# A change to a kernel

A Trainium2 kernel in raw Bass. Each change is traced through the code before it is run; then its result is given, and at the end why.

## The inputs

From the reference program:

~~~python
D_MODEL = 1024
BATCH = 1
SEQ = 512
DEPTH = 2
N_EVEN = (DEPTH + 1) // 2
N_ODD = DEPTH // 2
POOL_WINDOWS = (2, 4, 8, 16)
POOL_GROUPS = 4
POOL_WIDTH = D_MODEL // 2
POOL_GDIM = POOL_WIDTH // POOL_GROUPS
SGU_GROUPS = 4
SGU_WIDTH = D_MODEL // 2
SGU_GDIM = SGU_WIDTH // SGU_GROUPS
SGU_CHUNK = 128
EVEN_IN = POOL_WIDTH + 2 * SGU_WIDTH
EVEN_MIX = POOL_WIDTH + SGU_WIDTH
NSA_HEADS = 8
NSA_KV_GROUPS = 2
NSA_HPG = NSA_HEADS // NSA_KV_GROUPS
NSA_HEAD_DIM = 64
NSA_WIDTH = NSA_HEADS * NSA_HEAD_DIM
NSA_KV_WIDTH = NSA_KV_GROUPS * NSA_HEAD_DIM
CMP_BLOCK = 32
CMP_STRIDE = 16
CMP_HIDDEN = 128
SEL_BLOCK = 64
SEL_TOPK = 16
WINDOW = 512
Q_BLOCK = 128
FORCE_SCORE = 1.0e4
ROPE_THETA = 500000.0
ROPE_DIM = NSA_HEAD_DIM // 4
RET_HEADS = 4
RET_HEAD_DIM = 128
RET_WIDTH = RET_HEADS * RET_HEAD_DIM
RET_CHUNK = 128
RET_THETA = 10000.0
ODD_IN = NSA_WIDTH + 6 * NSA_KV_WIDTH + 3 * NSA_HEADS + 4 * RET_WIDTH
ODD_MIX = NSA_WIDTH + RET_WIDTH
NEG_INF = -1.0e30
SEG = 128
def setup_inputs(seed=0):
    out = dict(first_inputs(seed))
    for name, value in second_inputs(seed + 1).items():
        if name != "x":
            out[name + "_2"] = value
    return out
def setup_inputs(seed=0):
    import zlib
    import numpy as np
    out = dict(_drawn_inputs(seed))
    spreads = {}
    factors = {'ev_sgu_ln_b': 4.5,
     'od_cmp_k_pos': 8.0,
     'attn_norm_2': 3.878,
     'out_norm_dil_2': 5.611,
     'out_norm_fox_2': 5.974,
     'ffn_norm_2': 7.216,
     'b_router_group_2': 8.0,
     'b_router_expert_2': 8.0,
     'final_norm_2': 2.728}
    for name, (base, spread) in spreads.items():
        noise = np.random.default_rng([zlib.crc32(name.encode()), seed]).standard_normal(out[name].shape)
        drawn = base * np.exp(spread * noise) if base else spread * noise
        out[name] = __import__('jax').numpy.asarray(drawn.astype(out[name].dtype))
    for name, factor in factors.items():
        out[name] = (out[name] * factor).astype(out[name].dtype)
    return out
~~~

## The kernel

This version passes the check below. Parts that the changes do not touch are left out, as marked.

~~~python
import numpy as np
from contextlib import ExitStack
import concourse.bass as bass
from concourse import mybir
fp32 = mybir.dt.float32
fp32r = mybir.dt.float32r
bf16 = mybir.dt.bfloat16
i32 = mybir.dt.int32
ALU = mybir.AluOpType
ACT = mybir.ActivationFunctionType
AX = mybir.AxisListType
P = 128
D = 1024
T = 512
MT = T // P
KT = D // P
# ... lines 17 to 21 left out
DH = 64
# ... lines 23 to 27 left out
HB = 64
# ... lines 29 to 40 left out
    def __init__(self, eng, sem, base=0):
        self.eng, self.sem, self.n = eng, sem, base
    def add(self, ins):
        ins.then_inc(self.sem, 1)
        self.n = self.n + 1
    def wait(self):
        self.eng.wait_ge(self.sem, self.n)
def program(nc, a, out):
# ... lines 49 to 52 left out
    with ctx:
        def sb(name, shape, dt=fp32):
            return ctx.enter_context(nc.sbuf_tensor(name, shape, dt))
        def sem(name):
            return ctx.enter_context(nc.semaphore(name))
# ... lines 58 to 60 left out
        OPS = nc.alloc_sbuf_tensor_at("OPS", [P, 2 * KT, T], fp32, offset=OPS_AT)
# ... lines 62 to 64 left out
        HT = OPS[:, 0:KT]
        HTH, HTL = OPS_R[:, 0:KT], OPS_R[:, KT:2 * KT]
        BIAS = OPS[:, KT:KT + NH]
        X = sb("X", [P, MT, D])
        Y = sb("Y", [P, MT, D])
        Z = sb("Z", [P, MT * OD])
        ST_AT = -(-nc.sbuf_base // 32) * 32
        sb("st_area", [P, 2112])
        ST = nc.alloc_sbuf_tensor_at("ST", [P, 2112], fp32, offset=ST_AT)
        ST_R = nc.alloc_sbuf_tensor_at("ST_R", [P, 2112], fp32r, offset=ST_AT)
        WK = sb("WK", [P, 3072])
# ... lines 76 to 78 left out
        SIL = WK[:, 0:1536].rearrange("p (s n) -> p s n", s=3)
        RAW = WK[:, 2048:3072].rearrange("p (s n) -> p s n", s=2)
        GP = sb("GP", [P, 2, D])
        STG = sb("STG", [P, 1056])
        ident = sb("ident", [P, P])
# ... lines 84 to 89 left out
        gains = sb("gains", [P, 7, KT])
        stat = sb("stat", [P, 64])
        PB = ctx.enter_context(nc.psum_tensor("PB", [P, 8, 512], fp32))
        s_const = sem("const_loaded")
        s_upper = sem("triangle_loaded")
        s_gains = sem("gains_loaded")
# ... lines 96 to 121 left out
        def split_to(eng, name, n):
            for c in range(split_done[name], min(n, len(chunks))):
                if chunks[c]["words"]:
                    split_chunk(eng, name, c)
            split_done[name] = max(n, split_done[name])
        def wait_split(eng, n, it=0):
            eng.wait_ge(s_wlo, it * 3 + chunks[n]["splits"])
        def parts(n):
            o, w = (n % 3) * WR, chunks[n]["words"]
            return RING_R[:, o + HW:o + HW + w], RING_R[:, o:o + w]
# ... lines 132 to 142 left out
        class Sig:
            def __init__(self, name, total):
                if name not in shared:
                    shared[name] = [sem(name), 0]
                self.sem, self.base = shared[name]
                shared[name][1] += total
            def at(self, v):
                return self.sem, v + self.base
        class Norm:
# ... lines 152 to 165 left out
            def squares(self, act, m):
                if self.src_by_tile:
                    act.wait_ge(self.ready[0][m], 16)
                else:
                    act.wait_ge(self.ready[0], self.ready[1](m))
                for i, (c0, c1) in enumerate(self.parts):
                    nc.scalar.activation(SIL[:, 0:2, :].rearrange("p a b -> p (a b)")[:, 0:c1 - c0],
                                         self.src[:, m, c0:c1], ACT.Square,
                                         accum_out=stat[:, 8 * i + m:8 * i + m + 1]).then_inc(self.sq.sem, 1)
                    act.wait_ge(*self.sq.at(m * len(self.parts) + i + 1))
                    nc.scalar.activation(stat[:, 16 + 8 * i + m:17 + 8 * i + m], stat[:, 8 * i + m:8 * i + m + 1],
                                         ACT.Sqrt, bias=stat[:, 60:61], scale=1.0 / (c1 - c0)).then_inc(self.stats.sem, 1)
            def scale(self, act, m):
                if self.deferred:
                    return
                for i, (c0, c1) in enumerate(self.parts):
                    act.wait_ge(*self.rec.at(m * len(self.parts) + i + 1))
                    nc.scalar.activation(Y[:, m, c0:c1], self.src[:, m, c0:c1], ACT.Copy,
                                         scale=stat[:, 32 + 8 * i + m:33 + 8 * i + m]).then_inc(self.xn.sem, 1)
# ... lines 185 to 192 left out
            def rows_scaled(self, dve, m):
                dve.wait_ge(*self.rec.at(m + 1))
                turned = lambda x: x.rearrange("q (p k) -> q p k", k=KT)
                nc.vector.scalar_tensor_tensor(Y[:, m, :].rearrange("q (k p) -> q p k", k=KT), turned(self.src[:, m, :]),
                                               stat[:, 32 + m:33 + m], turned(self.rows), ALU.mult, ALU.mult
                                               ).then_inc(self.xn.sem, 1)
# ... lines 199 to 204 left out
            def evac(self, dve, m):
                for hf in range(2):
                    u = 2 * m + hf
                    dve.wait_ge(*self.tr.at(u + 1))
                    dst = RAW[:, hf, :].rearrange("p (a b) -> p a b", a=4) if self.split else self.place(HT, u)
                    done = (self.raw if self.split else self.ht).sem
                    if self.split and m:
                        dve.wait_ge(*self.ht.at(u - 1))
                    src = PB[:, u % 4, :].rearrange("p (a b) -> p a b", a=4)
                    if self.gain is None:
                        nc.vector.tensor_copy(dst, src).then_inc(done, 1)
                    else:
                        g = gains[:, self.gain, 4 * hf:4 * hf + 4].unsqueeze(2).to_broadcast([P, 4, P])
                        nc.vector.tensor_tensor(dst, src, g, ALU.mult).then_inc(done, 1)
# ... lines 219 to 223 left out
            def turn(self, pe, m):
                if self.deferred and self.src_by_tile:
                    pe.wait_ge(self.ready[0][m], 16)
                elif self.normed and not self.deferred:
                    pe.wait_ge(*self.xn.at((m + 1) * len(self.parts)))
                else:
                    pe.wait_ge(self.ready[0], self.ready[1](m))
                for hf in range(2):
                    u = 2 * m + hf
                    if u >= 4:
                        pe.wait_ge(*(self.raw if self.split else self.ht).at(u - 3))
                    for k in range(4):
                        t = nc.tensor.transpose(PB[:, u % 4, k * P:(k + 1) * P],
                                                (self.src if self.deferred else Y)[:, m, (4 * hf + k) * P:(4 * hf + k + 1) * P], ident[:])
                    t.then_inc(self.tr.sem, 1)
            def ready_tile(self, m):
                return self.ht.at(2 * (m + 1))
        class Proj:
# ... lines 242 to 266 left out
            def bank(self, u):
# ... lines 268 to 306 left out
            def take(self, eng, name, after=None, before=None):
                for j, (c0, c1) in enumerate(self.cols):
# ... lines 309 to 311 left out
                    for m in range(MT):
# ... lines 313 to 317 left out
                        dst, src = self.dst[:, m, c0:c1], self.bank(u)[:, 0:c1 - c0]
                        if j == self.paired:
                            dst = dst.rearrange("p (c a d) -> p a c d", a=2, d=DH)
# ... lines 321 to 324 left out
            def take_steps(self, eng, name, steps):
                last = len(self.cols) - 1
                for j, (c0, c1) in enumerate(self.cols):
# ... lines 328 to 331 left out
                    for m in range(MT):
# ... lines 333 to 336 left out
                        if e == name:
                            eng.wait_ge(*self.mm.at((MT + 1) * j + m + 2))
                            dst, src = self.dst[:, m, c0:c1], self.bank(u)[:, 0:c1 - c0]
                            if j == self.paired:
                                dst = dst.rearrange("p (c a d) -> p a c d", a=2, d=DH)
# ... lines 342 to 349 left out
        class Down:
# ... lines 351 to 423 left out
            def split_hidden(self, eng, name, j):
                f, o = self.ffn, 2 * (j % 4)
                z = Z[:, 2 * j * 512:(2 * j + 2) * 512].rearrange("p (a t) -> p a t", a=2)
                if name == "act":
                    eng.wait_ge(*f.hid.at(3 + 2 * j + 2))
                    eng.wait_ge(*(f.rows01.at(1) if j == 0 else f.um.at(FT) if j < 4 else self.free.at(j - 3)))
                    nc.scalar.activation(HTH[:, o:o + 2, :], z, ACT.Copy).then_inc(self.xhi.sem, 1)
# ... lines 431 to 440 left out
            def squares(self, act, m):
                act.wait_ge(*self.mm.at(m + 1))
                nc.scalar.activation(SIL[:, 0:2, :], PB[:, 2 * m:2 * m + 2, :], ACT.Square,
                                     accum_out=stat[:, m:m + 1]).then_inc(self.sq.sem, 1)
                act.wait_ge(*self.sq.at(m + 1))
                nc.scalar.activation(stat[:, 48 + m:49 + m], stat[:, m:m + 1], ACT.Sqrt,
                                     bias=stat[:, 60:61], scale=1.0 / D).then_inc(self.st.sem, 1)
            def added(self, dve, m):
                if self.gain_row is None:
                    dve.wait_ge(*self.mm.at(m + 1))
                    nc.vector.tensor_tensor(X[:, m, :], PB[:, 2 * m:2 * m + 2, :].rearrange("p a b -> p (a b)"),
                                            X[:, m, :], ALU.add).then_inc(self.xr.sem, 1)
                    return
                dve.wait_ge(*self.st.at(m + 1))
                nc.vector.reciprocal(stat[:, 52 + m:53 + m], stat[:, 48 + m:49 + m]).then_inc(self.rec.sem, 1)
                dve.wait_ge(*self.rec.at(m + 1))
# ... lines 457 to 460 left out
                nc.vector.tensor_tensor(X[:, m, :], Y[:, m, :], X[:, m, :], ALU.add).then_inc(self.xr.sem, 1)
            def act(self, act, norm):
# ... lines 463 to 478 left out
                norm.squares(act, 0)
                self.squares(act, 1)
                norm.scale(act, 0)
                norm.squares(act, 1)
                self.squares(act, 2)
                norm.scale(act, 1)
                norm.high(act, 0)
                norm.squares(act, 2)
# ... lines 487 to 492 stand in the diff
                norm.high(act, 3)
            def dve(self, dve, norm):
# ... lines 495 to 518 left out
                norm.evac(dve, 0)
                self.added(dve, 2)
                norm.low(dve, 0)
                norm.reciprocals(dve, 2)
                norm.evac(dve, 1)
                norm.low(dve, 1)
# ... lines 525 to 530 stand in the diff
            def rows_act(self, act, norm):
                self.splits(act, "act")
                for m in range(MT):
                    norm.squares(act, m)
# ... lines 535 to 553 left out
            def turns(self, norm):
                def first(pe):
                    pe.wait_ge(*self.xr.at(3))
                return {(0, 0, 0): first, (0, 0, 1): lambda pe: norm.turn(pe, 2), (0, 0, 2): lambda pe: norm.turn(pe, 3)}
            def ready(self):
                return self.xr.sem, lambda m: self.xr.base + m + 1
        BANK = (4, 6, 0)
        class GateUp:
# ... lines 562 to 576 left out
            def all_tiles(self, eng, tile, done=0):
                for k in range(done, 3 if done else 0):
                    tile(0, k)
                with eng.Fori(1 if done else 0, FT // 3) as it:
                    for k in range(3):
                        tile(it, k)
                for k in range(FT - FT // 3 * 3):
                    tile(FT // 3, k)
            def pe(self, pe, down):
# ... lines 586 to 603 stand in the diff
                    pe.wait_ge(*self.hid.at(it * 3 + (k + 1)))
                    w = [x.rearrange("p (t k n) -> p t k n", t=2, k=KT) for x in parts(n)]
                    for t in range(2):
                        for kk in range(KT):
                            x = products(k, t, kk, w, slice(0, T))
                            if last and (t, kk) == (1, 1):
# ... lines 610 to 616 stand in the diff
                    act.wait_ge(*self.gm.at(it * 3 + (k + 1)))
                    act.wait_ge(*self.hid.at(it * 3 + (k + 1)))
                    nc.scalar.activation(SIL[:, k, :], PB[:, BANK[k], :], ACT.Silu).then_inc(self.sl.sem, 1)
                    split_chunk(act, "act", self.n0 + k + 2, it)
                self.all_tiles(act, tile)
                split_done["act"] = self.n0 + FT + 2
            def dve(self, dve, down):
# ... lines 624 to 626 left out
                def tile(it, k):
# ... lines 628 to 631 left out
                    dve.wait_ge(*self.um.at(it * 3 + (k + 1)))
# ... lines 633 to 718 left out
            def at(*calls):
                def go(pe):
                    for f, g in calls:
                        f(pe, g)
                return go
# ... lines 724 to 744 left out
            def at(*calls):
                return lambda: [f(g) for f, g in calls]
# ... lines 747 to 867 left out
        def angles_dve(dve, ch):
            dve.wait_ge(s_od, 16 * 11)
            ang, kk, t1 = [SIL[:, i, 0:MT * 72] for i in range(3)]
# ... lines 871 to 1069 left out
        def cmp_turn(pe, i):
# ... lines 1071 to 1076 left out
            for g in range(2):
                for m in range(MT):
                    rows = Zo[:, m, base + g * DH:base + (g + 1) * DH]
# ... lines 1080 to 1129 left out
            def at(*calls):
                def go(pe):
                    for f, x in calls:
                        f(pe, x)
                return go
# ... lines 1135 to 1407 left out
        def rows_scaled(eng, u, a):
            c, i, r = NSA[u]
            p = PRn[u % 2][:, a, 0:width(u)]
            g = 12 * a + 3 * c + 1 + r
            return eng.tensor_scalar(p, p, nosc[:, u % 4, a:a + 1], gate_s[:, i, g:g + 1], ALU.mult, ALU.mult)
        def nsa_pool(pool):
            for u in range(NU):
                pool.wait_ge(*a_r.at(u + 1))
                if width(u) <= 2 * P:
                    rows_scaled(nc.gpsimd, u, 0).then_inc(a_n1.sem, 1)
                rows_scaled(nc.gpsimd, u, 1).then_inc(a_n1.sem, 1)
                if u in (2, 4):
# ... lines 1420 to 1422 left out
                    nc.gpsimd.tensor_tensor(p, p, cden[:, a, :].unsqueeze(2).to_broadcast([P, 16, NQ]), ALU.mult).then_inc(a_cr, 1)
# ... lines 1424 to 1437 left out
        T_SETS = [(KA_, kdT, 1.0), (QA_, qdT, 0.125), (KF_, kfT, 1.0), (QF_, qfT, 0.125)]
# ... lines 1439 to 1455 left out
        q_te = {"act": sem("two_T_act"), "dve": sem("two_T_dve")}
        lfT, ltT = STG[0:NH, 0:512], STG[0:NH, 512:1024]
# ... lines 1458 to 1464 stand in the diff
        p_2 = Proj("in2", n5, a["w_in_2"][0], FP_, Z2, alt, order=[1, 0, 2, 4, 3, 5], banks=4)
        def forget_split_act():
            nc.scalar.wait_ge(s_2, 16 * 3)
            nc.scalar.wait_ge(b_dr, 16)
            nc.scalar.activation(fp_h, fp_raw, ACT.Copy).then_inc(g_w, 1)
        def forget_split_dve():
            nc.vector.wait_ge(g_w, 1)
            nc.vector.tensor_tensor(fp_l, fp_raw, fp_h.bitcast(fp32), ALU.subtract).then_inc(g_w, 1)
        def forget_pe(pe):
            pe.wait_ge(g_w, 2)
# ... lines 1475 to 1482 left out
        def rstd_diagonals(pool):
            for m in range(MT):
                pool.wait_ge(*n5.rec.at(m + 1))
# ... lines 1486 to 1503 left out
        def turn_take(s):
            def go(eng):
                base, dst, scale = T_SETS[s]
                act = eng is nc.scalar
                for c in ((0, 2) if act else (1, 3)):
                    eng.wait_ge(q_mm2, 4 * s + c + 1)
                    if act:
                        nc.scalar.activation(dst[c], PB[:, c, :], ACT.Copy, scale=scale).then_inc(q_te["act"], 1)
                    else:
                        nc.vector.tensor_scalar(dst[c], PB[:, c, :], scale, None, ALU.mult).then_inc(q_te["dve"], 1)
# ... lines 1514 to 1758 left out
        def load_sums(sp, half):
            if half == 0:
                sp.wait_ge(g_dr, 16)
            else:
                sp.wait_ge(g_ck, 16)
                sp.wait_ge(*t_mx.at(NU2))
            src = bass.AP(c_dram.tensor, half * 4 * T, [[0, P], [T, 4], [1, T]])
            sp.dma_start(Y[:, :, half * 512:(half + 1) * 512], src).then_inc(g_ck, 16)
        d_2 = Down("out2", KT, a["w_out_2"][0], None, lambda eng, k: eng.wait_ge(*t_yl.at(k + 1)))
        chunks[d_2.n0 + 1]["done"] = t_half, MT
        n6 = Norm("n6", X, d_2.ready(), [(0, D)], rows=GP[:, 0, :], split=False)
        def out2_pe(pe):
# ... lines 1771 to 1779 left out
            def chunk_ready(j):
                wait_split(pe, d_2.n0 + j)
                pe.wait_ge(*t_yl.at(2 * j + 2))
            for j in range(2):
                chunk_ready(j)
                for m in range(MT):
# ... lines 1786 to 1790 left out
                    t = tile(j, m, j == 0, j == 1)
                    if j == 1:
# ... lines 1793 to 1811 stand in the diff
                return nc.vector.scalar_tensor_tensor(X[:, m, :], src, stat[:, 40 + 4 * f + m:41 + 4 * f + m], X[:, m, :],
                                                      ALU.mult, ALU.add)
            def dil_added(m):
                dve.wait_ge(t_half, m + 1)
                dve.wait_ge(*t_rs.at(1))
                half(0, m).then_inc(t_hx, 1)
            def added(m):
                dve.wait_ge(*d_2.mm.at(m + 1))
                dve.wait_ge(*t_rs.at(2))
                dve.wait_ge(t_hx, m + 1)
                half(1, m).then_inc(d_2.xr.sem, 1)
            dil_added(0)
            dil_added(1)
            dil_added(2)
# ... lines 1826 to 1851 stand in the diff
        io64, pair128, io7, iob, pidx = Zr(NE), Zr(NPAIR), Zr(7), Zr(NO), Zr(1)
        n_io = o_[0] - o_io
        lg = Zr(MT * 36).rearrange("p (m n) -> p m n", m=MT)
        L = lambda n: Zr(MT * n).rearrange("p (m n) -> p m n", m=MT)
        gm, g_oh, g_t, g_s, g1 = L(1), L(4), L(4), L(4), L(1)
# ... lines 1857 to 1868 left out
        idxv = Zr(NPAIR)
        outi = sb("slot_rows", [P, NPAIR], i32)
        cnt7 = Zr(7 * NE).rearrange("p (e j) -> p e j", j=7)
        bex = Zr(NO * NE).rearrange("p (b e) -> p b e", e=NE)
        bexs = Zr(NO)
        widx = sb("weight_rows", [P, NO], i32)
# ... lines 1875 to 1880 stand in the diff
        q_rk = sem("router_rank_mm")
        q_oh = sem("router_onehot")
        q_id = sem("router_index_mm")
        q_done = sem("router_done")
        q_out = sem("slot_rows_ready")
        s_h2 = sem("h2_rows_stored")
# ... lines 1887 to 1902 stand in the diff
            for j in range(MT - 1):
                t = nc.tensor.matmul(PB[:, 5, (j + 1) * NE:MT * NE], ones[:],
# ... lines 1905 to 1907 left out
            for n in range(2 * MT):
                if n % MT == 0:
# ... lines 1910 to 1925 stand in the diff
            def ts(o, x, s1, s2, op0, op1=None):
                ch.wait()
                ch.add(nc.vector.tensor_scalar(o, x, s1, s2, op0, op1) if op1 is not None
                       else nc.vector.tensor_scalar(o, x, s1, None, op0))
            def red(o, x, op):
                ch.wait()
                ch.add(nc.vector.tensor_reduce(o, x, AX.X, op))
            def first_max(oh, x, mx_, n, tmp):
                tt(oh, x, bc(mx_, n), ALU.is_equal)
                tt(tmp, oh, pri[:, 0:n].unsqueeze(1).to_broadcast([P, MT, n]), ALU.mult)
                red(pm, tmp, ALU.max)
                tt(oh, tmp, bc(pm, n), ALU.is_equal)
# ... lines 1938 to 1944 stand in the diff
            tt(grouped(t32), grouped(lg[:, :, 4:36]), each_expert(g_oh), ALU.mult)
            red(sel, t32.rearrange("p m (g e) -> p m e g", g=NG), ALU.add)
# ... lines 1947 to 1996 left out
            nc.vector.tensor_tensor(ohb.rearrange("p (k m) n -> p k m n", k=2), ohb.rearrange("p (k m) n -> p k m n", k=2),
                                    tokid.unsqueeze(1).unsqueeze(3).to_broadcast([P, 2, MT, NPAIR]), ALU.mult).then_inc(q_oh, 1)
# ... lines 1999 to 2031 left out
        m_z = sem("rows_cleared")
# ... lines 2033 to 2046 left out
        def moe_fill(sp):
            for i in range(NPAIR):
                sp.dma_start(slot_dram[i * P:(i + 1) * P, :].rearrange("p (k n) -> p k n", n=P),
                             ones[:].unsqueeze(1).to_broadcast([P, KT, P])).then_inc(m_fill, 16)
        def load_down(eng, s):
            for b in range(2):
                rows = slice((2 * pair_of[s] + b) * P, (2 * pair_of[s] + b + 1) * P)
                eng.dma_start(moe_d[s % 2][:, b].rearrange("p j n -> p (j n)"), w_rows[2][rows, :]
                              ).then_inc(m_wd[s % 2], 16)
        def moe_sync(sp):
            def load_gate_up(p):
                for b in range(2):
                    rows = slice((2 * p + b) * P, (2 * p + b + 1) * P)
                    for t in range(2):
                        sp.dma_start(moe_gu[p % 2][:, b, t].rearrange("p k n -> p (k n)"), w_rows[t][rows, :]
                                     ).then_inc(m_w[p % 2], 16)
            n = len(chunks)
            for c in range(n - 3, n):
                s, v = chunks[c]["done"]
# ... lines 2066 to 2072 stand in the diff
            for p in range(2, NE // 2):
                sp.wait_ge(m_gu, step_of[p - 2] + 1)
                load_gate_up(p)
# ... lines 2076 to 2082 stand in the diff
                if s >= 2:
                    pool.wait_ge(m_t, 2 * (s - 1))
                nc.gpsimd.indirect_dma_start(
                    Xg[:, s % 2, :], None, h2_dram[:, :],
                    bass.IndirectOffsetOnAxis(ap=idxi[:, pair_of[s]:pair_of[s] + 1], axis=0),
# ... lines 2088 to 2105 left out
            def store(s):
                pool.wait_ge(m_od, 2 * s + 2)
                nc.gpsimd.indirect_dma_start(
                    slot_dram[:, :], bass.IndirectOffsetOnAxis(ap=outi[:, pair_of[s]:pair_of[s] + 1], axis=0),
                    Ob[s % 2], None, bounds_check=NB * HB - 1, oob_is_err=False).then_inc(m_st[s % 2], 16)
# ... lines 2111 to 2125 left out
        def moe_pe(pe):
# ... lines 2127 to 2150 left out
            def down(s):
# ... lines 2152 to 2236 left out
        def last_dve(dve):
# ... lines 2238 to 2245 left out
            def normed(m):
                dve.wait_ge(*l_st.at(m + 1))
                nc.vector.reciprocal(stat[:, 32 + m:33 + m], stat[:, 16 + m:17 + m]).then_inc(l_r.sem, 1)
# ... lines 2249 to 2256 left out
        def last_act(act):
            nc.scalar.activation(stat[:, 62:63], stat[:, 60:61], ACT.Sqrt)
            for m in range(MT):
                act.wait_ge(*l_a.at(2 * (m + 1)))
                nc.scalar.activation(SIL[:, 0:2, :].rearrange("p a b -> p (a b)"), X[:, m, :], ACT.Square,
                                     accum_out=stat[:, m:m + 1]).then_inc(l_sq.sem, 1)
                act.wait_ge(*l_sq.at(m + 1))
                nc.scalar.activation(stat[:, 16 + m:17 + m], stat[:, m:m + 1], ACT.Sqrt, bias=stat[:, 60:61],
                                     scale=1.0 / D).then_inc(l_st.sem, 1)
# ... lines 2266 to 2269 left out
        def _(sp):
            sp.wait_ge(s_init, 1)
            sp.dma_start(ident[:], a["c_ident"]).then_inc(s_const, 16)
            x_v = a["x"][0].rearrange("(m p) n -> p m n", p=P)
            sp.dma_start(X[:, 0, :], x_v[:, 0, :]).then_inc(s_x[0], 16)
            load_chunk(sp, 0)
            sp.dma_start(X[:, 1, :], x_v[:, 1, :]).then_inc(s_x[1], 16)
            sp.dma_start(X[:, 2, :], x_v[:, 2, :]).then_inc(s_x[2], 16)
            sp.dma_start(X[:, 3, :], x_v[:, 3, :]).then_inc(s_x[3], 16)
# ... lines 2279 to 2288 left out
            for m in range(MT):
                sp.wait_ge(*l_y.at(m + 1))
                sp.dma_start(out_v[:, m, :], Y[:, m, :]).then_inc(s_out, 16)
            sp.wait_ge(s_out, 16 * MT)
        @block.gpsimd
        def _(pool):
            nc.gpsimd.memset(ones[:], 1.0).then_inc(s_init, 1)
            nc.gpsimd.memset(hidc[:], 0.0).then_inc(c_z, 1)
# ... lines 2297 to 2303 stand in the diff
            for dst, src in ((poolA, a["c_poolA"]), (poolB, a["c_poolB"]),
                             (poolW, a["ev_pool_w"][0].rearrange("g c d -> c g d")),
# ... lines 2306 to 2310 left out
                pool.dma_start(dst, src, allow_slow_non_contiguous=True).then_inc(s_ev, 16)
            load_gain(pool, 0)
            load_gain(pool, 1)
            for dst, src in ((posi[:], a["positions"][0].rearrange("(m p) -> p m", p=P)),
# ... lines 2315 to 2320 left out
                pool.dma_start(dst, src, allow_slow_non_contiguous=True).then_inc(s_od, 16)
            for dst, src in ((bfr[:], a["b_forget_2"].rearrange("a h -> h a")), (rb[:], a["rel_bias_2"]),
                             (ST[:, 2048:2048 + KT * NH].rearrange("p (k n) -> p k n", k=KT),
                              a["w_in_2"][0].rearrange("(k p) n -> p k n", p=P)[:, :, FP_:FP_ + NH])):
                pool.dma_start(dst, src, allow_slow_non_contiguous=True).then_inc(s_2, 16)
            for dst, src in ((ohot, a["c_onehot"]), (badd, a["c_badd"].to_broadcast([NH, TW]))):
                pool.dma_start(dst, src, allow_slow_non_contiguous=True).then_inc(s_2b, 16)
# ... lines 2328 to 2332 left out
            pool.wait_ge(*d_f0.xr.at(MT))
            pool.dma_start(cmp_w1[1], w1_v[1]).then_inc(s_w1, 16)
            pool.wait_ge(*n3.ready_tile(MT - 1))
# ... lines 2336 to 2344 left out
            pool.wait_ge(*d_f1.xr.at(MT))
            load_bias(pool, 0)
            pool.wait_ge(*n5.ready_tile(MT - 1))
# ... lines 2348 to 2351 left out
            pool.dma_start(c_dram[:, :], ltT).then_inc(g_dr, 16)
            two_pool(pool)
# ... lines 2354 to 2368 stand in the diff
            last_pool(pool)
        @block.scalar
        def _(act):
            act.wait_ge(s_init, 3)
            nc.scalar.activation(stat[:, 62:63], stat[:, 60:61], ACT.Sqrt).then_inc(s_init, 1)
            n1.high(act, 0)
            split_to(act, "act", 1)
# ... lines 2376 to 2398 left out
        def _(dve):
            dve.wait_ge(s_const, 16)
            dve.wait_ge(s_gains, 16)
# ... lines 2402 to 2449 left out
def shape_constants():
    f = np.float32
    p, c = np.arange(P)[:, None], np.arange(P)[None, :]
    k = {"c_ident": (p == c).astype(f), "c_upper": (p <= c).astype(f), "c_strict": (p < c).astype(f)}
    poolA, poolB = np.zeros((P, 4, 2, P), f), np.zeros((P, 4, P), f)
    for g, w in enumerate((2, 4, 8, 16)):
        for v in range(2):
            count = np.minimum(c + 1, w) if v == 0 else w
# ... lines 2458 to 2463 stand in the diff
    i8, i64 = np.arange(0, 16, 2, dtype=f), np.arange(0, 128, 2, dtype=f)
    inv = np.concatenate([f(1) / (f(500000.0) ** (i8 / f(16))), f(1) / (f(10000.0) ** (i64 / f(128)))])
    k["c_invf"] = inv.astype(f)[None]
    tq = np.arange(MT)[None, :] * P + p
    k["c_cvalid"] = (tq >= CB - 1).astype(f)
    k["c_causal"] = np.where(c <= p, 0, -BIG).astype(f)
    cm = np.full((P, MT, NC + 1), -BIG, f)
# ... lines 2471 to 2485 left out
def kernel(**inputs):
# ... lines 2487 to 2489 left out
    arrays = {n: np.ascontiguousarray(v) for n, v in inputs.items()}
    arrays.update(shape_constants())
# ... lines 2492 to 2498 stand in the diff
           for n, v in arrays.items()}
    out = nc.dram_tensor("out_x", (1, T, D), fp32, kind="ExternalOutput").ap()
    program(nc, aps, out)
    r = run_bass_kernel_spmd(nc, [{"in_" + n: v for n, v in arrays.items()}], core_ids=[0])
    return r.results[0]["out_x"]
~~~

## The check

Each version is built for the chip and then run in the instruction-level simulator with its race detector on. The run must end, and the outputs must be finite and agree with the reference within bounds. A version can fail by a data race, a semaphore race, a deadlock, NaN or inf, wrong values, a read of memory that it has not written, or a refusal by the build. The simulator fills memory that was never written with NaN and refuses most reads of bytes that still belong to an earlier tile.

## Change 1, to the kernel above

~~~diff
--- before.py
+++ after.py
@@ -487,6 +487,7 @@
                 norm.scale(act, 2)
                 norm.high(act, 1)
                 self.squares(act, 3)
+                split_to(act, "act", self.n0 + self.NJ + 2)
                 norm.squares(act, 3)
                 norm.scale(act, 3)
                 norm.high(act, 2)
@@ -525,6 +526,7 @@
                 self.added(dve, 3)
                 norm.evac(dve, 2)
                 norm.reciprocals(dve, 3)
+                split_to(dve, "dve", self.n0 + self.NJ + 2)
                 norm.low(dve, 2)
                 norm.evac(dve, 3)
                 norm.low(dve, 3)
@@ -586,18 +588,27 @@
                 def products(k, t, kk, w, c):
                     return product(PB[:, BANK[k] + t, c], (w[0][:, t, kk], w[1][:, t, kk]), (HTH[:, kk, c], HTL[:, kk, c]),
                                    start=(kk == 0), stop=(kk == KT - 1))
+                def half(k, t, h):
+                    w = [x.rearrange("p (t k n) -> p t k n", t=2, k=KT) for x in parts(self.n0 + k)]
+                    for kk in range(KT):
+                        x = products(k, t, kk, w, slice(2 * h * P, 2 * (h + 1) * P))
+                    return x
                 def first():
                     wait_split(pe, self.n0)
-                    w = [x.rearrange("p (t k n) -> p t k n", t=2, k=KT) for x in parts(self.n0)]
                     pe.wait_ge(*down.xr.at(3))
-                    for h in range(2):
-                        self.norm.turn(pe, 2 + h)
-                        pe.wait_ge(*self.norm.ready_tile(2 * h + 1))
-                        for t in range(2):
-                            for kk in range(KT):
-                                x = products(0, t, kk, w, slice(2 * h * P, 2 * (h + 1) * P))
-                            if h == 1:
-                                x.then_inc((self.gm if t == 0 else self.um).sem, 1)
+                    self.norm.turn(pe, 2)
+                    pe.wait_ge(*self.norm.ready_tile(1))
+                    half(0, 0, 0)
+                    half(0, 1, 0)
+                    pe.wait_ge(*down.xr.at(4))
+                    self.norm.turn(pe, 3)
+                    wait_split(pe, self.n0 + 1)
+                    half(1, 0, 0)
+                    half(1, 1, 0)
+                    pe.wait_ge(*self.norm.ready_tile(3))
+                    for k in range(2):
+                        half(k, 0, 1).then_inc(self.gm.sem, 1)
+                        half(k, 1, 1).then_inc(self.um.sem, 1)
                 def tile(it, k):
                     n, last = self.n0 + k, isinstance(it, int) and it * 3 + k == FT - 1
                     wait_split(pe, n, it)
@@ -610,7 +621,7 @@
                                 x.then_inc(self.rows01.sem, 1)
                         x.then_inc((self.gm if t == 0 else self.um).sem, 1)
                 first()
-                self.all_tiles(pe, tile, 1)
+                self.all_tiles(pe, tile, 2)
             def act(self, act):
                 split_to(act, "act", self.n0 + 2)
                 def tile(it, k):
@@ -1458,7 +1469,7 @@
         leT, lzT = JUNK[0:NH, 0:512], JUNK[0:NH, 512:1024]
         c_dram = nc.dram_tensor("forget_sums", [NH, T], fp32).ap()
         CK = [Y[:, h % 4, h // 4 * 512:h // 4 * 512 + 512] for h in range(NH)]
-        g_w = sem("forget_weights_split")
+        g_w = sem("narrow_weights_ready")
         g_dg = sem("rstd_diagonals")
         fp_raw = ST[:, 2048:2048 + KT * NH]
         fp_h, fp_l = ST_R[:, 0:KT * NH], ST_R[:, 2048:2048 + KT * NH]
@@ -1793,19 +1804,44 @@
                         t.then_inc(t_half, 1)
                 if j == 0:
                     t.then_inc(d_2.free.sem, 1)
+            turned_at = {(2, 3): 0, (3, 2): 1, (3, 3): 2}
             for m in range(MT):
                 pe.wait_ge(t_hx, m + 1)
                 for j in (2, 3):
                     if m == 0:
                         chunk_ready(j)
-                    if m == MT - 1:
-                        n6.turn(pe, j - 2)
+                    if (m, j) in turned_at:
+                        router_turn(pe, turned_at[m, j])
                     t = tile(j, m, j == 2, j == 3)
                 t.then_inc(d_2.mm.sem, 1)
+        def router_turn(pe, m):
+            pe.wait_ge(*d_2.xr.at(m + 1))
+            if m >= 2:
+                pe.wait_ge(*q_hd.at(m - 1))
+                pe.wait_ge(*q_ha.at(m - 1))
+            for hf in range(2):
+                for k in range(4):
+                    t = nc.tensor.transpose(PB[:, 2 * (m % 2) + hf, k * P:(k + 1) * P],
+                                            X[:, m, (4 * hf + k) * P:(4 * hf + k + 1) * P], ident[:])
+                t.then_inc(n6.tr.sem, 1)
+        def router_x(m, hf):
+            return (HT[:, 4 * hf:4 * hf + 4, m * P:(m + 1) * P], PB[:, 2 * (m % 2) + hf, :].rearrange("p (a b) -> p a b", a=4))
+        def router_x_act(act, m):
+            act.wait_ge(*n6.tr.at(2 * m + 2))
+            nc.scalar.activation(*router_x(m, 1), ACT.Copy).then_inc(q_ha.sem, 1)
+        def router_x_dve(dve, m):
+            dve.wait_ge(*n6.tr.at(2 * m + 1))
+            nc.vector.tensor_copy(*router_x(m, 0)).then_inc(q_hd.sem, 1)
         def out2_act(act):
             split_to(act, "act", d_2.n0 + 4)
-            for m in range(MT):
-                n6.squares(act, m)
+            n6.squares(act, 0)
+            n6.squares(act, 1)
+            router_x_act(act, 0)
+            n6.squares(act, 2)
+            router_x_act(act, 1)
+            router_x_act(act, 2)
+            router_x_act(act, 3)
+            n6.squares(act, 3)
         def out2_dve(dve):
             def half(f, m):
                 src = PB[:, 2 * m:2 * m + 2, :].rearrange("p a b -> p (a b)")
@@ -1826,26 +1862,29 @@
             split_to(dve, "dve", d_2.n0 + 4)
             dil_added(3)
             wait_gain(dve, 4)
+            dve.wait_ge(s_rc, 16 * 7)
+            nc.vector.tensor_tensor(wrt, wrt, gains[:, 6, :].unsqueeze(2).to_broadcast([P, KT, 36]), ALU.mult).then_inc(g_w, 1)
             added(0)
             n6.reciprocals(dve, 0)
             n6.rows_scaled(dve, 0)
             added(1)
             n6.reciprocals(dve, 1)
             n6.rows_scaled(dve, 1)
+            router_x_dve(dve, 0)
             added(2)
-            n6.evac(dve, 0)
             n6.reciprocals(dve, 2)
+            router_x_dve(dve, 1)
             n6.rows_scaled(dve, 2)
-            n6.evac(dve, 1)
+            router_x_dve(dve, 2)
             added(3)
-            n6.evac(dve, 2)
+            router_x_dve(dve, 3)
             n6.reciprocals(dve, 3)
-            n6.rows_scaled(dve, 3)
-            n6.evac(dve, 3)
         o_ = [0]
         Zr = lambda words: (Z[:, o_[0]:o_[0] + words], o_.__setitem__(0, o_[0] + words))[0]
         wrt = Zr(KT * 36).rearrange("p (k n) -> p k n", k=KT)
         brt = Zr(36)
+        fold = Zr(36)
+        lgT = ST[:, 1536:2048]
         strict = Zr(P)
         o_io = o_[0]
         io128, iopair, tokid, pri = Zr(P), Zr(NPAIR), Zr(MT), Zr(EG)
@@ -1875,6 +1914,11 @@
         ohp = ST[:, 0:2 * MT * P].rearrange("p (s n) -> p s n", s=2 * MT)
         ohb = ST[:, 1280:1280 + 2 * MT * NPAIR].rearrange("p (s n) -> p s n", s=2 * MT)
         s_rc = sem("router_consts")
+        q_ha = Sig("norm_raw", MT)
+        q_hd = Sig("norm_high", MT)
+        q_tm = Sig("proj_mm", 3)
+        q_ta = Sig("proj_out_act", 4)
+        q_td = Sig("proj_out_dve", 3)
         q_mm = sem("router_logits_mm")
         q_ch = sem("router_chain")
         q_ex = sem("router_exp")
@@ -1887,16 +1931,31 @@
         def bc(x, n):
             return x.to_broadcast([P, MT, n])
         def router_pe(pe):
-            pe.wait_ge(s_rc, 16 * 6)
-            pe.wait_ge(*d_2.xr.at(3))
-            for m in range(MT):
-                if m in (0, 2):
-                    n6.turn(pe, 2 + m // 2)
-                pe.wait_ge(*n6.ready_tile(m))
-                for k in range(KT):
-                    t = nc.tensor.matmul(PB[:, 4, m * 36:(m + 1) * 36], HT[:, k, m * P:(m + 1) * P], wrt[:, k, :],
-                                         start=(k == 0), stop=(k == KT - 1))
-            t.then_inc(q_mm, 1)
+            def rows(n):
+                c = router_rows(n)
+                m1 = c.stop // P
+                pe.wait_ge(*q_hd.at(m1))
+                pe.wait_ge(*q_ha.at(m1))
+                for k in range(0, KT, 2):
+                    for b in range(2):
+                        t = nc.tensor.matmul(PB[b * HB:b * HB + 36, ROWS_BANK[n], c], wrt[:, k + b, :], HT[:, k + b, c],
+                                             start=(k == 0), stop=(k == KT - 2))
+                t.then_inc(q_tm.sem, 1)
+            def folded(n, m0, m1, bank):
+                pe.wait_ge(*q_ta.at(n))
+                pe.wait_ge(*q_td.at(n))
+                for m in range(m0, m1):
+                    t = nc.tensor.matmul(PB[:, bank, m * 36:(m + 1) * 36], lgT[:, m * P:(m + 1) * P], fold,
+                                         start=True, stop=True)
+                t.then_inc(q_mm, 1)
+            pe.wait_ge(s_rc, 16 * 7)
+            pe.wait_ge(g_w, 3)
+            rows(0)
+            router_turn(pe, 3)
+            rows(1)
+            rows(2)
+            folded(2, 0, 3, 6)
+            folded(3, 3, 4, 4)
             pe.wait_ge(q_done, 1)
             aw = aa.rearrange("p m n -> p (m n)")
             nc.tensor.matmul(PB[:, 5, 0:MT * NE], strict, aw, start=True, stop=False)
@@ -1910,16 +1969,38 @@
                     pe.wait_ge(q_oh, n // MT + 2)
                 t = nc.tensor.matmul(PB[:, 7, 0:NPAIR], ohp[:, n, :], ohb[:, n, :], start=(n == 0), stop=(n == 2 * MT - 1))
             t.then_inc(q_id, 1)
+        last_rows = RAW.rearrange("p a b -> p (a b)")
+        def router_last_rows(pool):
+            pool.wait_ge(*q_ta.at(4))
+            nc.gpsimd.tensor_tensor(Y[:, MT - 1, :].rearrange("q (k p) -> q p k", k=KT), last_rows.rearrange("q (p k) -> q p k", k=KT),
+                                    n6.rows.rearrange("q (p k) -> q p k", k=KT), ALU.mult).then_inc(n6.xn.sem, 1)
+        ROWS_BANK = (4, 5, 7)
+        def router_rows(n):
+            return slice(*((0, 2 * P), (2 * P, 3 * P), (3 * P, 4 * P))[n])
         def router_act(act):
-            act.wait_ge(q_ch, 3)
+            act.wait_ge(m_z, 1)
+            for n in range(3):
+                act.wait_ge(*q_tm.at(n + 1))
+                nc.scalar.activation(lgT[0:36, router_rows(n)], PB[0:36, ROWS_BANK[n], router_rows(n)], ACT.Copy).then_inc(q_ta.sem, 1)
+            act.wait_ge(*n6.rec.at(MT))
+            nc.scalar.activation(last_rows, X[:, MT - 1, :], ACT.Copy, scale=stat[:, 35:36]).then_inc(q_ta.sem, 1)
+            act.wait_ge(q_ch, ROUTER_E)
             nc.scalar.activation(g_t, g_t, ACT.Exp).then_inc(q_ex, 1)
             act.wait_ge(q_ch, ROUTER_V)
             nc.scalar.activation(w2_, w2_, ACT.Exp).then_inc(q_ex, 1)
-        ROUTER_V = 23
+        ROUTER_E = 6
+        ROUTER_V = 26
         def router_dve(dve):
-            dve.wait_ge(s_rc, 16 * 6)
-            dve.wait_ge(q_mm, 1)
+            dve.wait_ge(m_z, 1)
+            for n in range(3):
+                dve.wait_ge(*q_tm.at(n + 1))
+                nc.vector.tensor_copy(lgT[HB:HB + 36, router_rows(n)], PB[HB:HB + 36, ROWS_BANK[n], router_rows(n)]).then_inc(q_td.sem, 1)
             ch = Chain(dve, q_ch)
+            dve.wait_ge(*n6.rec.at(MT))
+            for m in range(MT):
+                dve.wait_ge(q_mm, 1 if m < MT - 1 else 2)
+                ch.add(nc.vector.scalar_tensor_tensor(lg[:, m, :], PB[:, 6 if m < MT - 1 else 4, m * 36:(m + 1) * 36], stat[:, 32 + m:33 + m], brt,
+                                                      ALU.mult, ALU.add))
             def tt(o, x, y, op):
                 ch.wait() if ch.n else None
                 ch.add(nc.vector.tensor_tensor(o, x, y, op))
@@ -1938,7 +2019,6 @@
             grouped = lambda x: x.rearrange("p m (g e) -> p m g e", g=NG)
             each_group = lambda x: x.unsqueeze(2).to_broadcast([P, MT, NG, EG])
             each_expert = lambda x: x.unsqueeze(3).to_broadcast([P, MT, NG, EG])
-            tt(lg, PB[:, 4, 0:MT * 36].rearrange("p (m n) -> p m n", m=MT), brt.unsqueeze(1).to_broadcast([P, MT, 36]), ALU.add)
             red(gm, lg[:, :, 0:4], ALU.max)
             tt(g_t, lg[:, :, 0:4], bc(gm, 4), ALU.subtract)
             first_max(g_oh, lg[:, :, 0:4], gm, 4, g_s)
@@ -2066,7 +2146,7 @@
                 sp.wait_ge(s, v)
             load_gate_up(0)
             load_down(sp, 0)
-            sp.wait_ge(q_mm, 1)
+            sp.wait_ge(*q_tm.at(3))
             load_gate_up(1)
             sp.wait_ge(s_h2, 16 * MT)
             load_down(sp, 1)
@@ -2076,7 +2156,7 @@
         def moe_clear(pool):
             nc.gpsimd.memset(Xg, 0.0).then_inc(m_z, 1)
         def moe_pool(pool):
-            pool.wait_ge(m_z, 1)
+            pool.wait_ge(m_z, 2)
             pool.wait_ge(s_h2, 16 * MT)
             pool.wait_ge(q_done, 2)
             def gather(s):
@@ -2297,7 +2377,7 @@
             nc.gpsimd.memset(zero_b[:], 0.0).then_inc(c_z, 1)
             nc.gpsimd.memset(stat[:, 60:61], 1e-6).then_inc(s_init, 1)
             nc.gpsimd.memset(stat[:, 61:62], 1e-5).then_inc(s_init, 1)
-            pool.dma_start(gains[:, 0:6, :], a["c_gains"]).then_inc(s_gains, 16)
+            pool.dma_start(gains[:], a["c_gains"]).then_inc(s_gains, 16)
             pool.wait_ge(ring_full[0], 32)
             pool.dma_start(upper[:], a["c_upper"]).then_inc(s_upper, 16)
             pool.wait_ge(ring_full[1], 32)
@@ -2354,15 +2434,19 @@
             load_gain(pool, 4)
             load_gain(pool, 5)
             pool.wait_ge(*t_out.at(KT))
-            for dst, src in ((wrt[:, :, 0:4], a["w_router_group_2"][0].rearrange("(p k) n -> p k n", p=P)),
-                             (wrt[:, :, 4:36], a["w_router_expert_2"][0].rearrange("(p k) n -> p k n", p=P)),
+            for dst, src in ((wrt[:, :, 0:4], a["w_router_group_2"][0].rearrange("(k p) n -> p k n", p=P)),
+                             (wrt[:, :, 4:36], a["w_router_expert_2"][0].rearrange("(k p) n -> p k n", p=P)),
+                             (fold, a["c_fold"]),
                              (brt[:, 0:4], a["b_router_group_2"].to_broadcast([P, 4])),
                              (brt[:, 4:36], a["b_router_expert_2"].to_broadcast([P, NE])),
                              (strict, a["c_strict"]),
                              (Z[:, o_io:o_io + n_io], a["c_iotas"])):
                 pool.dma_start(dst, src, allow_slow_non_contiguous=True).then_inc(s_rc, 16)
+            nc.gpsimd.memset(lgT, 0.0).then_inc(m_z, 1)
             moe_clear(pool)
             for m in range(MT):
+                if m == MT - 1:
+                    router_last_rows(pool)
                 pool.wait_ge(*n6.xn.at(m + 1))
                 pool.dma_start(h2_dram[m * P:(m + 1) * P, :], Y[:, m, :]).then_inc(s_h2, 16)
             moe_pool(pool)
@@ -2458,6 +2542,7 @@
             poolA[:, g, v] = ((p <= c) & (p > c - w)) / count - (p == c)
         poolB[:, g] = ((p > c + P - w)) / f(w)
     k["c_poolA"], k["c_poolB"] = poolA, poolB
+    k["c_fold"] = ((p % HB == np.arange(36)[None, :])).astype(f)
     tok = np.arange(MT)[None, :, None] * P + np.arange(P)[:, None, None]
     log_gamma = np.log1p(-2.0 ** (-5.0 - np.arange(RH)))[None, None, :]
     k["c_gamma"] = np.stack([np.exp(tok * log_gamma), np.exp(-tok * log_gamma) * RD ** -0.5], axis=1).astype(f)
@@ -2492,7 +2577,7 @@
     per_k = lambda v: np.asarray(v, np.float32).reshape(-1, P).T
     arrays["c_gains"] = np.ascontiguousarray(np.stack(
         [per_k(arrays[n][i]) for n, i in (("ln_mix_pre", 0), ("ln_mix_pre", 1), ("ln_ffn_pre", 0), ("ln_ffn_pre", 1), ("attn_norm_2", 0))]
-        + [per_k(np.concatenate([arrays["out_norm_dil_2"][0], arrays["out_norm_fox_2"][0]]))], axis=1))
+        + [per_k(np.concatenate([arrays["out_norm_dil_2"][0], arrays["out_norm_fox_2"][0]])), per_k(arrays["ffn_norm_2"][0])], axis=1))
     pairs = np.arange(512).reshape(2, 4, DH).transpose(1, 0, 2).reshape(-1)
     arrays["od_w_out"] = arrays["od_w_out"][:, np.concatenate([pairs, np.arange(512, D)])]
     aps = {n: nc.dram_tensor("in_" + n, v.shape, mybir.dt.from_np(v.dtype), kind="ExternalInput").ap()
~~~

### Trace

Step 1. Hunks in order.
- `Down.act` and `Down.dve` gain `split_to(..., self.n0 + self.NJ + 2)`: ring slots, `s_wlo`.
- `GateUp.pe.first` computes tiles 0 and 1 in halves: banks 4-7, `gm`, `um`; `all_tiles(pe, tile, 2)`.
- `g_w` is renamed and gains a third increment.
- `out2_pe` uses `router_turn` on X: banks 0-3, `n6.tr`. `router_x_act` and `router_x_dve` fill HT and count on `q_ha`, `q_hd`.
- `out2_dve` scales `wrt` by `gains[:, 6]`, and `rows_scaled(3)` leaves.
- `fold` is added in Z, `lgT = ST[:, 1536:2048]`, and five `Sig` objects.
- `router_pe` has `rows` (banks 4, 5, 7) and `folded` (banks 6, 4).
- `router_last_rows` runs on Pool from RAW. `router_act` and `router_dve` are reworked, with `ROUTER_E = 6` and `ROUTER_V = 26`.
- `sp` waits `q_tm.at(3)`; `m_z` becomes 2; `gains[:]` is loaded whole; `s_rc` has seven DMAs; the router weights load as `(k p)`; `c_fold` and a seventh gain are added.

Step 2. Earlier splits. Chunk n0+NJ+1 takes the slot of chunk n0+NJ-2, a chunk of this Down. Could Act wait on work that it blocks? It has just passed `self.squares(act, 3)`, which waits `mm.at(4)`, so Down's products have finished. DVE has passed `added(3)`. GateUp's own `split_to(act, n0 + 2)` then finds `split_done` advanced. The body of `split_chunk` is left out; the printed order has no cycle.

Step 3. `first`. Turn 2 uses u=4,5, banks 0,1, guarded by `raw.at(1)` and `raw.at(2)`. `half(0, t, 0)` writes banks 4,5 columns 0:256, after `xr.at(3)` released Down's tile 2. Is bank 6 free for `half(1, ...)`? Down tile 3 sits in banks 6,7, and `pe.wait_ge(*down.xr.at(4))` closes that. Turn 3 (banks 2,3) waits `raw.at(3)` and `raw.at(4)`, supplied by `evac(1)`. Later `half(k, t, 1)` starts a new group on columns 256:512 of the same bank. Starting clears bits, not data, and the first half's group is complete, so its sums stay.

Step 4. Counts. The halves give gm 1, um 1, gm 2, um 2. `all_tiles(..., 2)` runs `range(2, 3)`, tile 2, then Fori from 1. The dropped wait is `hid.at(2)` for bank 6; `xr.at(4)` covers the last reader of that bank. Right halves read HT columns 256:512 only after `ready_tile(3)`.

Step 5. `out2_pe` by hand. At (2,3), `router_turn(0)` waits `xr.at(1)` and writes banks 0,1, whose reader `added(0)` is done. At (3,2), turn 1 waits `xr.at(2)`, banks 2,3. At (3,3), turn 2 waits `xr.at(3)`, `q_hd.at(1)`, `q_ha.at(1)`. Does this cycle? DVE runs added(0), added(1), `router_x_dve(0)` needing tr 1, then added(2) needing `mm.at(3)`. The turn precedes tile (2,3) in PE order and needs only xr 1. DVE then takes x(1) on tr 3, x(2) on tr 5 and added(3) on mm 4; turn 2 needs xr 3, already given. Act runs squares 0, 1, x(0), squares 2, x(1), x(2), x(3), squares 3. x(3) needs tr 8 from `router_turn(3)`, which needs xr 4 and q counts 2. No cycle.

Step 6. HT overlays HTH. Could `router_x(m)` overwrite an operand that out2 still reads? It writes columns m*P:(m+1)*P after turn m, which waits `xr.at(m + 1)` and thus `mm.at(m + 1)`, the last product of token tile m. The operand slice inside `tile` is left out; per-m columns fit the loop. Act reads banks 1/3 and DVE banks 0/2, so there is no collision.

Step 7. `rows`. Outputs are partitions 0:36 and 64:100 in one bank, with starts 0 and 64. The Trainium skill's PSUM page clears per bank and written quadrant: b=0 touches quadrants 0,1 and b=1 quadrants 2,3, so the interleaved groups do not clear each other. k steps 0,2,4,6; stop at 6. Bank 4 is free by xr 3, bank 5 likewise, and bank 7 by xr 4 in `router_turn(3)`. Act reads 0:36 and DVE 64:100 of the same bank together: different quadrants, which that page measures clean.

Step 8. `lgT` rows 36:64 and 100:128: who writes them? `memset(lgT, 0.0)`, and both copiers wait `m_z` 1. `fold` is 1 where p%64 equals the column, so partitions n and n+64 add, giving even k plus odd k. `folded(2, 0, 3, 6)` needs columns 0:384, which rows 0 and 1 supply. `folded(3, 3, 4, 4)` reuses bank 4 after both readers counted 3. `ohb` is written after the chain consumed q_mm 2. Whether older users of ST 1536:2048 have finished at `t_out.at(KT)` is in left-out lines.

Step 9. Arithmetic. HT holds X[k*128+p]; the weights load as `(k p)`; `per_k` yields v[k*128+p]. The product is scaled by `stat[:, 32 + m]`, then `brt` is added, which equals the former normalised logits. `gains` has seven slots and `c_gains` now seven rows. A left-out writer of slot 6 cannot be excluded. `wrt` is scaled after `s_rc` 112, and PE waits `g_w` 3.

Step 10. Chain. Four `lg` adds give 4, `red(gm)` 5, `tt(g_t)` 6: `ROUTER_E` is right. The old position of `g_t` was 3, so the shift is +3 and 23 becomes 26. The first `red` waits for 4, covering all of `lg`. Each `scalar_tensor_tensor` has one PSUM tensor input, which is legal.

Step 11. Last rows. Act writes RAW after `rec.at(4)` and counts q_ta 4. Pool multiplies by `n6.rows` in the same permuted view as `rows_scaled`, all SBUF, then xn reaches 4 (three from DVE, one from Pool). The gain row's arrival is ordered through DVE's `wait_gain`, rec and q_ta. `load_gate_up(1)` now waits for the last read of HT and `wrt`, as before; whether its buffer touches WK is left out.

Step 12. Reused semaphores. `Sig("norm_raw", MT)` takes its base from earlier totals. Norm's constructor is left out; if n6 with `split=False` reserved raw counts, the waits would hang. n6's `ht` now receives none, but no later printed wait uses it. The new totals match the increments: 4, 4, 3, 4, 3. The increments of `norm_raw` and `norm_high` pass to other engines than earlier phases used, yet each earlier phase is consumed before out2. `m_z` 1 comes from the first Pool memset, and 2 gates the gathers.

Step 13. Weighing. No printed line shows a fault. The remaining risks are the hidden base of `norm_raw`, the age of ST 1536:2048, RAW overlays and gain slot 6. The riskiest visible access is `half(1, 0, 0)` writing bank 6, closed by `pe.wait_ge(*down.xr.at(4))`. The forecast is that the version passes.

Verdict before the run: it passes the check (chance of passing: 76 in 100).

### Result

The version passed the check. It also gave the right result on a Trainium2 chip.

## Why change 1 passed

A near version failed with a data race:

~~~text
PsumBankConflict: PSUM bank conflict (core 0): Activation READ(PB) and the earlier PE WRITE(PB) both use PSUM bank 4, partitions 0-31, and nothing orders them: the earlier instruction is PE instruction #6882 and engine Activation is only synchronized with PE instructions through #6875.
Prior Instruction I-10783 :  PE Matmult out=[dt.float32@PB_set+2304:[[4096, 36], [1, 128]]] in=[dt.float32@OPS_49_set+3328:[[8192, 128], [1, 128]], dt.float32@Z_set+216:[[13408, 128], [1, 36]]] start_tensor_calc=False stop_tensor_calc=True tile_size=(128, 64) tile_position=(0, 0) 
[cut]
~~~

From that version to this one (the hunks that bear on the fault; 8 others are left out):

~~~diff
--- before.py
+++ after.py
@@ -1922,27 +1932,29 @@
             return x.to_broadcast([P, MT, n])
         def router_pe(pe):
-            def rows(m0, m1):
+            def rows(n):
+                c = router_rows(n)
+                m1 = c.stop // P
                 pe.wait_ge(*q_hd.at(m1))
                 pe.wait_ge(*q_ha.at(m1))
-                c = slice(m0 * P, m1 * P)
                 for k in range(0, KT, 2):
                     for b in range(2):
-                        t = nc.tensor.matmul(PB[b * HB:b * HB + 36, 4, c], wrt[:, k + b, :], HT[:, k + b, c],
+                        t = nc.tensor.matmul(PB[b * HB:b * HB + 36, ROWS_BANK[n], c], wrt[:, k + b, :], HT[:, k + b, c],
                                              start=(k == 0), stop=(k == KT - 2))
                 t.then_inc(q_tm.sem, 1)
-            def folded(n, m0, m1):
+            def folded(n, m0, m1, bank):
                 pe.wait_ge(*q_ta.at(n))
                 pe.wait_ge(*q_td.at(n))
                 for m in range(m0, m1):
-                    nc.tensor.matmul(PB[:, 6, m * 36:(m + 1) * 36], lgT[:, m * P:(m + 1) * P], fold,
-                                     start=True, stop=True).then_inc(q_mm, 1)
+                    t = nc.tensor.matmul(PB[:, bank, m * 36:(m + 1) * 36], lgT[:, m * P:(m + 1) * P], fold,
+                                         start=True, stop=True)
+                t.then_inc(q_mm, 1)
             pe.wait_ge(s_rc, 16 * 7)
             pe.wait_ge(g_w, 3)
-            rows(0, 2)
+            rows(0)
             router_turn(pe, 3)
-            rows(2, 3)
-            rows(3, 4)
-            folded(2, 0, 3)
-            folded(3, 3, 4)
+            rows(1)
+            rows(2)
+            folded(2, 0, 3, 6)
+            folded(3, 3, 4, 4)
             pe.wait_ge(q_done, 1)
             aw = aa.rearrange("p m n -> p (m n)")
@@ -1958,4 +1970,10 @@
                 t = nc.tensor.matmul(PB[:, 7, 0:NPAIR], ohp[:, n, :], ohb[:, n, :], start=(n == 0), stop=(n == 2 * MT - 1))
             t.then_inc(q_id, 1)
+        last_rows = RAW.rearrange("p a b -> p (a b)")
+        def router_last_rows(pool):
+            pool.wait_ge(*q_ta.at(4))
+            nc.gpsimd.tensor_tensor(Y[:, MT - 1, :].rearrange("q (k p) -> q p k", k=KT), last_rows.rearrange("q (p k) -> q p k", k=KT),
+                                    n6.rows.rearrange("q (p k) -> q p k", k=KT), ALU.mult).then_inc(n6.xn.sem, 1)
+        ROWS_BANK = (4, 5, 7)
         def router_rows(n):
             return slice(*((0, 2 * P), (2 * P, 3 * P), (3 * P, 4 * P))[n])
@@ -1964,5 +1982,7 @@
             for n in range(3):
                 act.wait_ge(*q_tm.at(n + 1))
-                nc.scalar.activation(lgT[0:36, router_rows(n)], PB[0:36, 4, router_rows(n)], ACT.Copy).then_inc(q_ta.sem, 1)
+                nc.scalar.activation(lgT[0:36, router_rows(n)], PB[0:36, ROWS_BANK[n], router_rows(n)], ACT.Copy).then_inc(q_ta.sem, 1)
+            act.wait_ge(*n6.rec.at(MT))
+            nc.scalar.activation(last_rows, X[:, MT - 1, :], ACT.Copy, scale=stat[:, 35:36]).then_inc(q_ta.sem, 1)
             act.wait_ge(q_ch, ROUTER_E)
             nc.scalar.activation(g_t, g_t, ACT.Exp).then_inc(q_ex, 1)
@@ -1975,9 +1995,10 @@
             for n in range(3):
                 dve.wait_ge(*q_tm.at(n + 1))
-                nc.vector.tensor_copy(lgT[HB:HB + 36, router_rows(n)], PB[HB:HB + 36, 4, router_rows(n)]).then_inc(q_td.sem, 1)
+                nc.vector.tensor_copy(lgT[HB:HB + 36, router_rows(n)], PB[HB:HB + 36, ROWS_BANK[n], router_rows(n)]).then_inc(q_td.sem, 1)
             ch = Chain(dve, q_ch)
+            dve.wait_ge(*n6.rec.at(MT))
             for m in range(MT):
-                dve.wait_ge(q_mm, m + 1)
-                ch.add(nc.vector.scalar_tensor_tensor(lg[:, m, :], PB[:, 6, m * 36:(m + 1) * 36], stat[:, 32 + m:33 + m], brt,
+                dve.wait_ge(q_mm, 1 if m < MT - 1 else 2)
+                ch.add(nc.vector.scalar_tensor_tensor(lg[:, m, :], PB[:, 6 if m < MT - 1 else 4, m * 36:(m + 1) * 36], stat[:, 32 + m:33 + m], brt,
                                                       ALU.mult, ALU.add))
             def tt(o, x, y, op):
~~~

The easiest break is a bank collision between a router product and the readers of the previous one. The near version's `rows` wrote all token ranges into bank 4.

Its message names the earlier write as `PB_set+2304`: 2304 = 4*512 + 256, so bank 4, columns 256:384, 36 partitions. The operands at OPS +3328 (6*512 + 256) and Z +216 (6*36) give k=6, b=0 of `rows(2, 3)`. The reading instruction is cut. It is likely Act's copy of columns 0:256, released by `q_tm` 1, while PE went on. Nothing made PE wait for that copy, and the columns differ, so disjoint bytes do not help.

The rule comes from the message, and the Trainium skill's PSUM page agrees: two engines on one bank and quadrant must be ordered.

Here `ROWS_BANK = (4, 5, 7)` gives each range its own bank, in the products and in both copies. Within the router's logits, bank 4 is written again only by `folded(3, 3, 4, 4)`, after `q_ta.at(3)` and `q_td.at(3)`. Bank 6 gets one increment after its three products, so DVE reads it with no further write under way. The near version counted each product in bank 6 separately, which by the same rule exposed DVE's reads; its printed message does not show that pair. Act and DVE read one bank together, but in different quadrants.

The trace in hindsight. The forecast was right. The account is incomplete, though: Step 7 checked that each bank was free of out2's readers and that Act and DVE use different quadrants. It never asked whether PE writes the next range while those two still read the last, which is the fault of the near version. Step 8 closed the reuse of bank 4, but the single increment for bank 6 was not examined. Step 13 ranked `half(1, 0, 0)` as riskiest instead. The doubts about the `norm_raw` base, older use of ST 1536:2048, the RAW overlay and gain slot 6 rested on left-out lines. The passing run shows that none of them broke the check. The bodies of `split_chunk` and of the `tile` that `out2_pe` calls were not printed either.

To carry over. When a product is split into ranges so that other engines can copy one range while PE computes the next, check that each range has its own PSUM bank or its own quadrants of a bank, or that PE waits for the readers; disjoint columns of one bank and quadrant are not enough.
